# A change to a kernel

A Trainium2 kernel in raw Bass. Each change is traced through the code before it is run; then its result is given, and at the end why.

## The inputs

From the reference program:

~~~python
D_MODEL = 1024
BATCH = 1
SEQ = 256
DEPTH = 1
HEAD_DIM = 64
NSA_HEADS = 8
NSA_KV_HEADS = 2
NSA_GROUP = NSA_HEADS // NSA_KV_HEADS
SB_HEADS = 8
CMP_BLOCK = 32
CMP_STRIDE = 16
CMP_HIDDEN = HEAD_DIM
SEL_BLOCK = 64
SEL_TOPK = 16
WINDOW = 512
NSA_QBLOCK = 64
SB_QBLOCK = 128
N_BUCKETS = 32
MAX_DISTANCE = 128
D_FF = 4 * D_MODEL
EPS = 1e-6
FORCED_BONUS = 1e4
NEG_BLOCK = -1e9
NEG_LOGIT = -1e30
Q_A_W = NSA_HEADS * HEAD_DIM
KV_A_W = NSA_KV_HEADS * HEAD_DIM
GATE_A_W = NSA_HEADS * 3
SB_W = SB_HEADS * HEAD_DIM
IN_SPLITS = (Q_A_W, KV_A_W, KV_A_W, KV_A_W, KV_A_W, KV_A_W, KV_A_W, GATE_A_W, SB_W, SB_W, SB_W, D_MODEL, D_MODEL)
IN_WIDTH = Q_A_W + 6 * KV_A_W + GATE_A_W + 3 * SB_W + 2 * D_MODEL
MEM_LEN = 256
CHUNK = 128
SG_GROUPS = 8
SG_GROUP_DIM = 64
SG_WIDTH = SG_GROUPS * SG_GROUP_DIM
MLA_HEADS = 8
MLA_NOPE = 64
MLA_ROPE = 32
MLA_V = 64
MLA_QK = MLA_NOPE + MLA_ROPE
MLA_Q_RANK = 384
MLA_KV_RANK = 256
MLA_WIDTH = MLA_HEADS * MLA_V
MEM_HEADS = 4
COL_U = 0
def setup_inputs(seed=0):
    out = dict(first_inputs(seed))
    for name, value in second_inputs(seed + 1).items():
        if name != "x":
            out[name + "_2"] = value
    return out
def setup_inputs(seed=0):
    import zlib
    import numpy as np
    out = dict(_drawn_inputs(seed))
    spreads = {}
    factors = {'rel_bias': 3.27,
     'norm1_g': 8.0,
     'norm2_g': 5.325,
     'cmp_k_w1': 3.374,
     'cmp_k_w2': 3.211,
     'q_norm_g': 8.0,
     'k_norm_g': 8.0,
     'ffn1_norm_2': 2.901,
     'mix_norm_2': 2.846,
     'b_gate_2': 21.573,
     'sg_ln_g_2': 39.058,
     'sg_ln_b_2': 64.0,
     'mla_cq_norm_2': 8.0,
     'mla_ckv_norm_2': 8.0,
     'mla_q_norm_2': 8.0,
     'mla_k_norm_2': 8.0,
     'mem_norm_2': 8.0,
     'mem_q_norm_2': 8.0,
     'mem_k_norm_2': 8.0,
     'ffn2_norm_2': 10.623,
     'sg_b_2': 6.536}
    for name, (base, spread) in spreads.items():
        noise = np.random.default_rng([zlib.crc32(name.encode()), seed]).standard_normal(out[name].shape)
        drawn = base * np.exp(spread * noise) if base else spread * noise
        out[name] = __import__('jax').numpy.asarray(drawn.astype(out[name].dtype))
    for name, factor in factors.items():
        out[name] = (out[name] * factor).astype(out[name].dtype)
    return out
~~~

## The kernel

This version passes the check below. Parts that the changes do not touch are left out, as marked.

~~~python
from contextlib import ExitStack
import numpy as np
import concourse.bass as bass
from concourse import mybir
F32 = mybir.dt.float32
F32R = mybir.dt.float32r
I32 = mybir.dt.int32
ACT = mybir.ActivationFunctionType
ALU = mybir.AluOpType
AX = mybir.AxisListType
P = 128
T = 256
TT = T // P
D = 1024
KD = D // P
HD = 64
# ... lines 17 to 20 left out
N_CMP = 15
# ... lines 22 to 35 left out
ADA_EARLY = 16
ADA_SB = (0, 2, 2, 2, 1, 2, 0, 0)
ADA_IN_KEYS, ADA_BEFORE_SB, ADA_IN_NSA, ADA_IN_UP, ADA_IN_MIX = 2, 5, (1, 3), (0, 2, 4), (0, 1, 2, 5, 6)
ADA_NSA = ADA_BEFORE_SB + sum(ADA_SB) + ADA_RING
ADA_UP = ADA_NSA + len(ADA_IN_NSA)
ADA_MIX = ADA_UP + len(ADA_IN_UP)
FIRST_BANKS = {"vsb0": 0, "vsb1": 1, "vsw0": 2, "vsw1": 2, "kc": 3, "vc": 3, "kb0": 4, "kb1": 4, "kb2": 5, "kb3": 5,
# ... lines 43 to 48 stand in the diff
PI_2 = 0.0019350051879882812
PI_3 = float(np.float32(TWO_PI - PI_1 - PI_2))
PI_LIMIT = 3.1415925
C_QA, C_KC, C_VC, C_KS, C_VS, C_KW, C_VW, C_GA, C_QB, C_KB, C_VB, C_MA, C_MB = (
    0, 512, 640, 768, 896, 1024, 1152, 1280, 1304, 1816, 2328, 2840, 3864)
D_U, D_V, D_CQ, D_CKV, D_KR, D_QM, D_GATE = 0, 512, 1024, 1408, 1664, 1696, 2208
def span(first, n=P):
    return list(range(first, first + n))
def rot(cols):
    half = len(cols) // 2
    return cols[half:] + cols[:half]
# ... lines 60 to 63 left out
def stream_chunks():
    out = []
    def stationary(name, cols, rows):
        for r in rows:
            out.append((name, r, cols))
# ... lines 69 to 72 left out
    full = [span(k * P) for k in range(KD)]
# ... lines 74 to 80 left out
    stationary("w_in", span(C_GA), full)
    for c in (C_KS, C_KW):
        stationary("w_in", span(c), full)
    for b in range(4):
        stationary("w_in", span(b * HD, HD) + span((4 + b) * HD, HD), full)
# ... lines 86 to 88 left out
    for c in (C_MA, C_MB):
        for b in range(KD):
            stationary("w_in", span(c + b * P), full)
    for m in range(KD):
        if m == 0:
            stationary("w_up_sb", span(m * P), half)
            stationary("mem_w_kv_2", span(m // 2 * P), full)
        stationary("w_up_nsa", span(m * P), [span(b * HD, HD) + span((4 + b) * HD, HD) for b in range(4)])
        if m:
            stationary("w_up_sb", span(m * P), half)
        if m and m % 2 == 0:
            stationary("mem_w_kv_2", span(m // 2 * P), full)
    for m in range(KD):
        stationary("w_out", span(m * P), full)
    moving("mem_w_kv_2", 512, 512, KD)
    for m in range(KF):
        stationary("mlp_w1", span(m * P), full)
    for m in range(KD):
        stationary("mlp_w2", span(m * P), [span(k * P) for k in range(KF)])
    def swiglu(gu, down):
        for m in range(KF2):
            stationary(gu, span(m * P), full)
            stationary(gu, span(DFF2 + m * P), full)
# ... lines 112 to 114 left out
    for b in range(3):
        stationary("w_in_2", span(D_CQ + b * P), full)
    for b in range(2):
        stationary("w_in_2", span(D_CKV + b * P), full)
    stationary("w_in_2", 4 * span(D_KR, 32), full)
    for b in range(4):
        stationary("w_in_2", span(D_QM + b * P), full)
# ... lines 122 to 146 left out
VECTORS = [("norm1_g", 8), ("norm2_g", 8), ("ffn1_norm_2", 8), ("mix_norm_2", 8), ("ffn2_norm_2", 8),
# ... lines 148 to 151 left out
AT = {}
_n = 0
for _name, _k in VECTORS:
    AT[_name] = _n
    _n += _k
N_COLS = _n
# ... lines 158 to 276 left out
ROW_X, ROW_MEM, ROW_1, ROW_2, ROW_3, ROW_4 = range(6)
def build(nc, stream, ada, c_d, x_t, mem_t, cols_d, mats_d, buckets_d, table_d, pos_d, cmp_w2_d,
# ... lines 279 to 281 left out
    with ExitStack() as ctx:
        def sb(name, shape, dt=F32):
            return ctx.enter_context(nc.sbuf_tensor(name, shape, dt))
        def sem(name):
            return ctx.enter_context(nc.semaphore(name))
# ... lines 287 to 305 left out
        ada_acc = sb_split("ada_acc", [P, 2, D])
# ... lines 307 to 309 left out
        cols = sb("cols", [P, N_COLS])
        half_bias = sb("half_bias", [P, 24])
# ... lines 312 to 314 left out
        body = sb_split("body", [P, 64, T])
# ... lines 316 to 320 left out
        bias = shared[:, 16:24, :]
        attn_a, attn_b = shared[:, 24:28, :], shared[:, 28:32, :]
        attn_c = bias[:, 0:4, :]
        k_squares = bias[:, 4:8, :]
        mem_hi, mem_lo = shared[:, 4:12, :], bias
        attn_a_lo1, attn_b_lo1 = pair_k[:, 0:4, :], pair_q[:, 4:8, :]
        attn_a_lo2, attn_c_lo2 = pair_q[:, 0:4, :], bias[:, 4:8, :]
        cmp_sb = attn_a[0:CMP_ROWS, 0, :].rearrange("p (w c) -> p w c", w=2)
        cmp_w2 = attn_a[:, 1, :].rearrange("p (w c) -> p w c", w=2)
        gates, merged = wide[:, 0:24, :], wide[:, 24:32, :]
# ... lines 331 to 349 left out
        buckets, bias_line, sg_b = lines[0:33, 0:512], lines[0:8, 512:1024], lines[0:1, :]
# ... lines 351 to 357 left out
        ada_flat = flat(ada_acc[:, :, :])
# ... lines 359 to 369 left out
        row_squares = turned[:, :, :, :].rearrange("p a b c -> p (a b c)").rearrange("p (k t) -> p k t", t=T)
        pos_i = sb("pos_i", [P, T], I32)
        rope_n = row_squares[:, 0:4, :]
        rope = ada_ring[:, 0, :].rearrange("p (b t) -> p b t", t=T)
        sg_w = ada_ring[:, 1, :].rearrange("p (g t) -> p g t", t=P)
        sg_ln = ada_ring[:, 2, :].rearrange("p (w f) -> p w f", w=2)
# ... lines 376 to 382 stand in the diff
        slot_split_by_pool = sem("slot_split_by_pool")
        ada_full = [sem(f"ada_full{i}") for i in range(ADA_RING)]
        ada_early_full = [sem(f"ada_early_full{i}") for i in range(len(spare))]
        ada_summed = sem("ada_summed")
        bank_full = [sem(f"bank_full{b}") for b in range(8)]
        bank_free = [sem(f"bank_free{b}") for b in range(8)]
        loaded = {n: sem(f"loaded_{n}") for n in ("c", "x", "x_end", "mem", "mem_end", "mem_back", "cols", "mats", "bias_in", "small", "pos", "sg", "bias")}
# ... lines 390 to 396 stand in the diff
        row_squares_ready, row_rinv_ready = sem("row_squares_ready"), sem("row_rinv_ready")
        row_gathering, row_gathered = sem("row_gathering"), sem("row_gathered")
        rinv_ready, normed = sem("rinv_ready"), sem("normed")
        u_normed, u_rounded, u_ready = sem("u_normed"), sem("u_rounded"), sem("u_ready")
        mod_ready, half_bias_ready = sem("mod_ready"), sem("half_bias_ready")
        gate_t_ready, tanh_ready = sem("gate_t_ready"), sem("tanh_ready")
        cmp_tanh_ready, cmp_rinv_ready, cmp_k_ready = sem("cmp_tanh_ready"), sem("cmp_rinv_ready"), sem("cmp_k_ready")
        sb_log_ready, softplus_ready, sb_logits_ready = sem("sb_log_ready"), sem("softplus_ready"), sem("sb_logits_ready")
        logits_ready, weights_raw, weights_ready = sem("logits_ready"), sem("weights_raw"), sem("weights_ready")
        merged_raw, merged_rounded, merged_ready = sem("merged_raw"), sem("merged_rounded"), sem("merged_ready")
        silu_ready = sem("silu_ready")
        gate_scaled, half_copied = sem("gate_scaled"), sem("half_copied")
# ... lines 409 to 412 left out
        mask_rounded = sem("mask_rounded")
        lines_cleared = sem("lines_cleared")
        hidden_raw, hidden_rounded, hidden_ready = sem("hidden_raw"), sem("hidden_rounded"), sem("hidden_ready")
        latent_ready, k_pe_ready = sem("latent_ready"), sem("k_pe_ready")
        rope_angle_ready, rope_ready = sem("rope_angle_ready"), sem("rope_ready")
        sg_var_ready, sg_dev_ready, sg_ln_ready = sem("sg_var_ready"), sem("sg_dev_ready"), sem("sg_ln_ready")
        sg_ready = sem("sg_ready")
        branches_added = sem("branches_added")
        gelu_ready, raw_gate_ready = sem("gelu_ready"), sem("raw_gate_ready")
        ones_ready = sem("ones_ready")
        act_step, dve_step = sem("act_step"), sem("dve_step")
        def full(eng, name):
            b, k = where[name]
            eng.wait_ge(bank_full[b], k + 1)
# ... lines 427 to 431 left out
        nth_split = {n: q for q, n in enumerate(split_slots)}
        first_of_pool = nth_split[next(i for i, c in enumerate(stream_chunks()) if c[0] == "w_in" and c[2] == span(C_MB)) // SLOT]
# ... lines 434 to 437 left out
        def gathered_blocks(row):
            return KD - 3 if row in (ROW_1, ROW_3) else KD - 1
        slot_at = {"x_ss": 0, **{f"u{k}": 2 * k for k in range(KD)}}
# ... lines 441 to 446 left out
        def splitter(split):
            at = {"next": 0}
            def ahead(name, reach=HALVES):
                while at["next"] < len(split_slots) and split_slots[at["next"]] < slot_at[name] + reach:
                    split(at["next"], split_slots[at["next"]])
                    at["next"] += 1
            return ahead
        def bank(name):
            return psum[where[name][0]]
        def free(ins, name):
            ins.then_inc(bank_free[where[name][0]], 1)
        def mat(name):
            return mats[:, MAT[name], :]
        def col(name, i=0, rows=slice(0, P)):
            return cols[rows, AT[name] + i:AT[name] + i + 1]
        def chain(eng, s):
            n = [0]
            def step(ins):
                n[0] += 1
                ins.then_inc(s, 1)
                eng.wait_ge(s, n[0])
            return step
        def backwards(ap, last, n, by=1):
            (step, rows), *middle, (inner, _) = ap.ap
            return bass.AP(ap.tensor, ap.offset + last * inner, [[step, rows], *middle, [-by * inner, n]])
# ... lines 472 to 476 left out
        def _(sp):
# ... lines 478 to 487 left out
            for half, name in ((slice(0, 4), "x"), (slice(4, 8), "x_end")):
                sp.dma_start(x[:, half, :], x_t[:, half, :]).then_inc(loaded[name], 16)
            sp.dma_start(c_row, c_d).then_inc(loaded["c"], 16)
            sp.dma_start(cols[:, :], cols_d).then_inc(loaded["cols"], 16)
            sp.dma_start(buckets, buckets_d).then_inc(loaded["bias_in"], 16)
            sp.dma_start(table[:, :], table_d).then_inc(loaded["bias_in"], 16)
# ... lines 494 to 497 left out
            for k in range(RING // 2, KD):
                load_ada_early(k)
                if k + 1 == KD:
                    sp.dma_start(mats[:, 1:, :], mats_d[:, 1:, :]).then_inc(loaded["mats"], 16)
                for n in (2 * k, 2 * k + 1):
                    load_again(n)
                if k == KD // 2:
                    for half, name in ((slice(0, 4), "mem"), (slice(4, 8), "mem_end")):
                        sp.dma_start(mem_n[:, half, :], mem_t[:, half, :]).then_inc(loaded[name], 16)
            for n in range(FIRST_SLOTS, 3 * RING):
                load_again(n)
            sp.dma_start(cmp_w2, cmp_w2_d).then_inc(loaded["small"], 16)
            for e, rr in enumerate((LO, HI)):
                sp.dma_start(kc_ext.rearrange("p w h t -> p (w h) t")[rr, :, T - e:T - e + 32],
                             cmp_pos_d[rr, :].unsqueeze(1).to_broadcast([HD, 4, 32])).then_inc(loaded["small"], 16)
            sp.dma_start(pos_i[:, :], pos_d).then_inc(loaded["pos"], 16)
# ... lines 514 to 526 left out
        def _(pe):
            at = {"chunk": 0, "owed": 0, "squares": 0}
            def mm(out, lhs, rhs, start=False, stop=False):
                return nc.tensor.matmul(out, lhs, rhs, start=start, stop=stop, skip_group_check=True)
            def claim(name):
                b, k = where[name]
                if k:
                    pe.wait_ge(bank_free[b], k)
                return psum[b]
            def done(ins, name):
                ins.then_inc(bank_full[where[name][0]], 1)
                slot_at[name] = max(at["chunk"] - 1, 0) // SLOT
# ... lines 539 to 587 left out
            def project_first(name, rhs, rounded, ready, before, halfway=None):
                ps = claim(name)
                hi, lo = rhs
                chunk = at["chunk"]
# ... lines 592 to 604 left out
                done(ins, name)
            def project_first_two(names, rhs, rounded, ready, before, halfway=None):
                hi, lo = rhs
                ps, weights, chunks = [claim(n) for n in names], [], []
                for n in names:
                    chunks.append(at["chunk"])
                    slot_at[n] = chunks[-1] // SLOT
                    weights.append(take(KD))
                for part_of_k in (range(KD - 1), range(KD - 1, KD)):
                    for t, (w_hi, w_lo) in enumerate(weights):
# ... lines 615 to 621 left out
                for t, (w_hi, w_lo) in enumerate(weights):
# ... lines 623 to 630 left out
            def project_tokens(names, k, lhs, width, halfway=None, ready=None):
                ps = [claim(n) for n in names]
                hi, lo = lhs
                for i in range(k):
                    if halfway and i == k // 2:
                        halfway()
                    chunk = at["chunk"]
# ... lines 638 to 640 left out
                    for t in range(TT):
# ... lines 642 to 647 left out
                        if i == k - 1:
                            done(ins, names[t])
            def sum_squares(name, matrix, n=1):
                ps = claim("ss_" + name)
                for i in range(n):
                    q = at["squares"]
                    at["squares"] += 1
                    pe.wait_ge(squares_ready, q + 1)
                    ins = mm(ps[:, 0:T], mat(matrix), squares[:, q % SQ, :], i == 0, i == n - 1)
                done(ins, "ss_" + name)
            def sum_gathered(name, row):
                ps = claim(name)
                pe.wait_ge(row_gathered, row - ROW_1 + 1)
                n = gathered_blocks(row)
                mm(ps[:, 0:T], mat("ones"), row_squares[:, n - 1, :], True)
                for i in range(n, KD):
# ... lines 664 to 678 stand in the diff
                     bank(n)[:, 0:512 if n in ("vsb0", "vsb1") else T] for n in FIRST_BANKS}
            def opens(name):
                return name in ("vsb0", "vsb1", "vsw0", "kc", "kb0", "kb2", "qb0", "qb2")
            def first_tokens(names, k, w_hi, w_lo):
                for t, n in enumerate(names):
                    at_t = slice(t * P, (t + 1) * P)
# ... lines 685 to 687 left out
                    if k == KD - 1 and len(names) > 1 and n.startswith("vsb"):
                        done(ins, n)
# ... lines 690 to 694 left out
            def both_done(ins, k, a, b):
                if k == KD - 1:
                    ins.then_inc(bank_full[FIRST_BANKS[a]], 2)
                    slot_at[a] = slot_at[b] = (at["chunk"] - 1) // SLOT
            for n in FIRST_BANKS:
                if opens(n):
                    claim(n)
            for k in range(KD):
                chunk = at["chunk"]
                w_hi, w_lo = take(SLOT)
                pe.wait_ge(u_ready, ROW_X * KD + k + 1)
# ... lines 706 to 715 left out
                chunk = at["chunk"]
                w_hi, w_lo = take(SLOT)
                for i, (a, b) in enumerate((("kb0", "kb1"), ("kb2", "kb3"), ("qb0", "qb1"), ("qb2", "qb3"))):
# ... lines 719 to 727 left out
            ps = claim("mem_ss")
            pe.wait_ge(mem_summed, 3)
            done(mm(ps[:, 0:T], mat("ones"), mem_squares[:, 0, :], True, True), "mem_ss")
            project("kw", KD, u_parts)
            pe.wait_ge(loaded["mats"], 16)
# ... lines 733 to 736 left out
            pe.wait_ge(loaded["small"], 48)
            for w, n in enumerate("kv"):
# ... lines 739 to 742 left out
                ps = claim(name)
                for i in range(CMP_CHUNKS):
                    chunk = at["chunk"]
                    pair = take_plain()
                    for j in (2 * i, 2 * i + 1):
                        ins = mm(ps[0:CMP_ROWS, 0:HD], kc_windows[:, w, 2 * j:2 * j + 545:CMP_STRIDE],
                                 pair[:, j % 2 * HD:(j % 2 + 1) * HD], j == 0, j == 2 * CMP_CHUNKS - 1)
                    if i < CMP_CHUNKS - 1:
                        give_back(ins, chunk)
                done(ins, name)
            def cmp_turn():
                for w, n in enumerate("kv"):
# ... lines 755 to 881 left out
            pe.wait_ge(loaded["mem_back"], 32)
# ... lines 883 to 892 left out
            for m in range(KD):
                project(f"mix{m}", KD, (merged, merged_lo1), (lambda i: pe.wait_ge(merged_ready, i + 1)) if m == 0 else None)
# ... lines 895 to 1053 left out
        def _(pool):
# ... lines 1055 to 1058 left out
            at = {"q": first_of_pool, "gathered": 0}
# ... lines 1060 to 1067 left out
            pool.dma_start(bias_rows, bias_line).then_inc(bias_stored, 16)
# ... lines 1069 to 1071 left out
            pool.dma_start(bias, bass.AP(bias_rows.tensor, bias_rows.offset, [[1, P], [512, 8], [1, T]])
                           ).then_inc(loaded["bias"], 16)
# ... lines 1074 to 1079 left out
            pool.wait_ge(loaded["bias"], 16)
            for t, seen in enumerate((P // CMP_STRIDE - 1, N_CMP)):
                pool.tensor_copy(bias_cmp[:, :, t, 0:seen], backwards(bias, (seen - 1) * CMP_STRIDE, seen, CMP_STRIDE)).then_inc(lines_ready, 1)
# ... lines 1083 to 1090 left out
            def gather_squares(row, last, meanwhile=None):
                for i in range(1, gathered_blocks(row)):
                    split_slots_until(f"{last}{i}")
                    pool.wait_ge(row_squares_ready, row * KD + i + 1)
                    ins = pool.tensor_tensor(row_squares[:, i, :], row_squares[:, i - 1, :], row_squares[:, i, :], ALU.add)
                    if i < gathered_blocks(row) - 1:
                        at["gathered"] += 1
                        ins.then_inc(row_gathering, 1)
                        pool.wait_ge(row_gathering, at["gathered"])
                        if meanwhile:
                            meanwhile(i)
                ins.then_inc(row_gathered, 1)
                if meanwhile:
                    meanwhile(gathered_blocks(row) - 1)
# ... lines 1105 to 1107 left out
            pool.dma_start(R(mem_hi), mem_parts_kept[0]).then_inc(loaded["mem_back"], 16)
# ... lines 1109 to 1111 left out
            pool.dma_start(R(mem_lo), mem_parts_kept[1]).then_inc(loaded["mem_back"], 16)
            load_ada(ADA_UP, ADA_MIX)
            gather_squares(ROW_1, "mix", lambda i: load_ada(ADA_MIX + i - 1, ADA_MIX + i))
            split_slots_until("mem_v1")
            load_ada(ADA_MIX + gathered_blocks(ROW_1) - 1, 48 - ADA_EARLY)
            pool.wait_ge(ada_summed, 48)
            pool.dma_start(sg_w[:, :, :], sg_w_d).then_inc(loaded["sg"], 16)
            pool.dma_start(sg_ln[:, :, :], sg_ln_d).then_inc(loaded["sg"], 16)
            pool.memset(lines[:, :], 0.0).then_inc(lines_cleared, 1)
            pool.wait_ge(lines_cleared, 1)
            pool.dma_start(sg_b, sg_b_d).then_inc(loaded["sg"], 16)
            pool.wait_ge(loaded["sg"], 48)
            pool.affine_select(out=sg_w[:, :, :], in_=sg_w[:, :, :], compare_op=ALU.is_ge, fill=0.0, base=0,
                               pattern=[[0, 8], [1, P]], channel_multiplier=-1).then_inc(sg_w_ready, 1)
            for row, last in ((ROW_2, "w2_"), (ROW_3, "f1d"), (ROW_4, "mix2_")):
                gather_squares(row, last)
            split_slots_until("f2d7")
        @block.scalar
        def _(act):
            n_squares, n_rinv, n_row = [0], [0], [0]
            step = chain(act, act_step)
            a = nc.scalar.activation
            def round_slot(q, n):
# ... lines 1135 to 1137 left out
                a(R(slot_round(q)), slot_weights(n), ACT.Copy).then_inc(slot_rounded, 1)
            ahead = splitter(round_slot)
            def output(name, reach=HALVES):
                ahead(name, reach)
                full(act, name)
# ... lines 1143 to 1150 left out
            def inv_rms(name, width, last_reader):
# ... lines 1152 to 1154 left out
                free(a(log_ms[:, :], bank("ss_" + name)[:, 0:T], ACT.Ln, scale=1.0 / width, bias=col("eps")), "ss_" + name)
# ... lines 1156 to 1158 left out
                a(rinv[:, n % 2, :], log_ms[:, :], ACT.Exp, scale=-0.5).then_inc(rinv_ready, 1)
                act.wait_ge(rinv_ready, n + 1)
            def row_square(dst, src, ready=None):
                for i in range(KD):
                    if ready:
                        ready(i)
                    a(dst[:, i, :], src[:, i, :], ACT.Square).then_inc(row_squares_ready, 1)
            def row_inv(name, reach=HALVES):
                n_row[0] += 1
                output(name, reach)
                free(a(log_ms[:, :], bank(name)[:, 0:T], ACT.Ln, scale=1.0 / D, bias=col("eps")), name)
                evacuated(act, name)
                a(row_rinv[:, :], log_ms[:, :], ACT.Exp, scale=-0.5).then_inc(row_rinv_ready, 1)
                act.wait_ge(row_rinv_ready, n_row[0])
            def round_row(row, hi, lo):
                for i in range(KD):
                    act.wait_ge(u_normed, (row - (row > ROW_2)) * KD + i + 1)
# ... lines 1176 to 1183 stand in the diff
            def copy(dst, name, src=None, reach=HALVES, **kw):
                output(name, reach)
                free(a(dst, bank(name)[:, 0:T] if src is None else src, ACT.Copy, **kw), name)
            def spread_heads(dst, name):
                output(name)
                src = bank(name)[:, :].rearrange("p (b s d) -> p b s d", s=2, d=HD)
# ... lines 1190 to 1210 stand in the diff
                        a(mem_squares[:, i, :], mem_n[:, i, :], ACT.Square).then_inc(row_squares_ready, 1)
            act.wait_ge(zeros_ready, 3)
            for t in range(TT):
                output(f"vsw{t}")
            for t in range(TT):
                src = bank(f"vsw{t}")[:, t * T:(t + 1) * T].rearrange("p (r s d) -> p r s d", r=2, d=HD)
                a(vcat[:, t, :, 0, 0:HD], src[:, :, 0, :], ACT.Copy)
                free(a(vcat[:, t, :, 1, HD:P], src[:, :, 1, :], ACT.Copy), f"vsw{t}")
            for t in range(TT):
                spread_heads(pair_v[:, t, :, :], f"vsb{t}")
            for w, n in enumerate(("kc", "vc")):
                output(n)
                for h, own in enumerate((LO, HI)):
                    for e, rr in enumerate((LO, HI)):
                        ins = a(kc_ext[rr, w, h, 0:T - e], bank(n)[own, w * T + e:(w + 1) * T], ACT.Copy)
                free(ins, n)
            def key_blocks(first):
                for b in (first, first + 1):
                    output(f"kb{b}")
                    ps = bank(f"kb{b}")[:, b % 2 * T:(b % 2 + 1) * T]
                    a(pair_k[LO, 2 * b, :], ps[LO, :], ACT.Copy)
                    free(a(pair_k[HI, 2 * b + 1, :], ps[HI, :], ACT.Copy), f"kb{b}")
# ... lines 1233 to 1238 left out
            inv_rms("ks", HD, None)
            for b in range(4):
                square(f"qa{b}")
                inv_rms(f"qa{b - 1}" if b else "kw", HD, (lambda: taken((None, "ks", "kw", "qa0")[b])) if b else None)
                if b == 0:
                    round_row(ROW_MEM, mem_n, mem_n_lo)
            act.wait_ge(loaded["mats"], 16)
            a(ident_rounded[:, :], mat("ident"), ACT.Copy).then_inc(mask_rounded, 1)
            a(R(mat("not_before")), mat("not_before"), ACT.Copy).then_inc(mask_rounded, 1)
            for w, n in enumerate("kv"):
                copy(cmp_sb[:, w, :].rearrange("p (r c) -> p r c", r=2), f"cmp_hid_{n}",
                     bank(f"cmp_hid_{n}")[0:CMP_ROWS, 0:HD].unsqueeze(1).to_broadcast([CMP_ROWS, 2, HD]))
                if n == "k":
                    inv_rms("qa3", HD, lambda: taken("qa1"))
            def sb_log(h):
                output(f"sbz{h}")
                w = sbw[:, h % 2, :, :]
                step(a(w[:, 0, :], bank(f"sbz{h}")[:, 0:384], ACT.Abs))
                step(a(w[:, 0, :], w[:, 0, :], ACT.Exp, scale=-1.0))
                a(w[:, 1, :], w[:, 0, :], ACT.Ln, bias=1.0).then_inc(sb_log_ready, 1)
# ... lines 1259 to 1261 left out
            def exps(i, parts):
# ... lines 1263 to 1268 left out
                for k, (src, dst) in parts.items():
                    ins = a(dst, src, ACT.Exp, scale=-1.0 if i < 8 else 1.0, bias=stats[:, i % 2, 0, k:k + 1], accum_out=stats[:, i % 2, 1, k:k + 1])
                ins.then_inc(weights_raw, 1)
            def nsa_exp(i):
                w = nsa_weights[i % 2]
                at = [w[:, 0:128], w[:, 128:256], w[:, 256:512], w[:, 512:768], w[:, 768:768 + N_CMP], w[:, 784:784 + N_CMP]]
                exps(i, {k: (s, s) for k, s in enumerate(at)})
            act.wait_ge(mem_stored, 32)
            sb_log(0)
            for h in range(8):
                if h == 7:
                    nc.scalar.preload_act_table_set("exp_and_others")
                copy(gates[:, h, :], f"ma{h}", reach=HALVES if h else HALVES - 1)
                if h == 0:
                    nc.scalar.preload_act_table_set("exp_and_others")
                    for w, n in enumerate("kv"):
                        output(f"cmp_turn_{n}", HALVES - 1)
                        for s, rr in enumerate((LO, HI)):
                            ins = a(cmp_tanh[rr, w, 0:N_CMP], bank(f"cmp_turn_{n}")[rr, s * N_CMP:(s + 1) * N_CMP], ACT.Tanh, scale=0.5)
                        ins.then_inc(cmp_tanh_ready, 1)
                    output("ga_turn", HALVES - 1)
                    free(a(gate_tanh[:, :, :], bank("ga_turn")[:, 0:48].rearrange("p (t g) -> p t g", t=TT), ACT.Tanh, scale=0.5), "ga_turn")
                    nc.scalar.preload_act_table_set("natural_log_exp_and_others")
                if h == 1:
                    output("cmp_out_k")
                    a(cmp_k[:, 0, 0:N_CMP], bank("cmp_out_k")[:, 0:N_CMP], ACT.Copy)
# ... lines 1295 to 1298 left out
                    a(vcmp[0:N_CMP, 0, 0:HD], ps[0:N_CMP, 0:HD], ACT.Copy)
                    free(a(vcmp[0:N_CMP, 1, HD:P], ps[0:N_CMP, HD:P], ACT.Copy), "cmp_out_v")
                if h == 2:
                    output("ss_cmp")
                    free(a(cmp_k[:, 2, 0:N_CMP], bank("ss_cmp")[:, 0:N_CMP], ACT.Ln, scale=1.0 / HD, bias=col("eps")), "ss_cmp")
                    taken("ss_cmp")
                    a(cmp_k[:, 3, 0:N_CMP], cmp_k[:, 2, 0:N_CMP], ACT.Exp, scale=-0.5).then_inc(cmp_rinv_ready, 1)
# ... lines 1306 to 1310 left out
            for i in range(8):
                output(f"mb{i}")
                free(a(gates[:, 8 + i, :], bank(f"mb{i}")[:, 0:T], ACT.Tanh, scale=0.5), f"mb{i}")
                if i < 7:
                    nsa_exp(i + 1)
                for br, c in enumerate("sw"):
                    output(f"nsat{i}{c}")
                    ps = bank(f"nsat{i}{c}")
                    a(turned[:, i % 2, br, 0:384], ps[:, 0:384], ACT.Copy)
                    free(a(turned_c[0:N_CMP, i % 2, br, :], ps[0:N_CMP, 384:512], ACT.Copy), f"nsat{i}{c}")
                if i % 2 == 0:
                    taken(f"ma{i + 1}")
                    a(gates[:, i:i + 2, :], gates[:, i:i + 2, :], ACT.Tanh, scale=0.5).then_inc(tanh_ready, 1)
            def round_merged(before, lo, first=None, then=None):
                for m in range(KD):
# ... lines 1326 to 1330 left out
                    a(R(merged[:, m, :]), lo[:, m, :], ACT.Copy).then_inc(merged_rounded, 1)
# ... lines 1332 to 1335 left out
            def round_hidden(i):
                a(R(hidden[:, i, :]), hidden_lo[:, i, :], ACT.Copy).then_inc(hidden_rounded, 1)
            def memory_key_square(m):
                if m % 2 == 0:
                    square(f"mem_k{m // 2}")
            def memory_key_inv(m):
                b = m // 2
                if m % 2:
                    inv_rms(f"mem_k{b}", P, lambda: taken(f"mem_k{b - 2}" if b >= 2 else f"qa{b + 2}"))
            nc.scalar.preload_act_table_set("natural_log_exp_and_others")
# ... lines 1346 to 1352 stand in the diff
            def copy_half(dst, name):
                output(name)
                a(dst, bank(name)[:, T:2 * T], ACT.Copy).then_inc(half_copied, 1)
            for m in range(KF):
                output(f"w1_{m}")
                if m >= 2:
                    act.wait_ge(hidden_raw, m - 1)
# ... lines 1360 to 1368 left out
            def round_and_square(row, last, i, gain, after):
# ... lines 1370 to 1372 left out
                a(R(u[:, i, :]), x[:, i, :], ACT.Copy, scale=col(gain, i)).then_inc(u_rounded, 1)
                if after:
                    ahead(after)
                a(row_squares[:, i, :], x[:, i, :], ACT.Square).then_inc(row_squares_ready, 1)
            for i in range(KD):
                if i == 4:
                    nc.scalar.preload_act_table_set("natural_log_exp_and_others")
                round_and_square(ROW_2, "w2_", i, "ffn1_norm_2", None)
            row_inv("x2_ss")
            nc.scalar.preload_act_table_set("silu_and_others")
            def swiglu(p, before):
                for m in range(KF2):
# ... lines 1385 to 1394 left out
                    a(part[:, m % 2, :], part[:, m % 2, :], ACT.Silu).then_inc(silu_ready, 1)
# ... lines 1396 to 1403 left out
            def round_raw(i):
                taken(f"f1d{i}")
                a(R(raw[:, i, :]), x[:, i, :], ACT.Copy, scale=col("mix_norm_2", i)).then_inc(raw_rounded, 1)
# ... lines 1407 to 1411 left out
            nc.scalar.preload_act_table_set("natural_log_exp_and_others")
# ... lines 1413 to 1415 left out
            def latent_block(i, name, gain, k):
                square(name)
                free(a(latent[:, i, :], bank(name)[:, 0:T], ACT.Copy, scale=col(gain, k)), name)
# ... lines 1419 to 1471 left out
            a(sg_stat[:, :, 9], sg_stat[:, :, 8], ACT.Exp, scale=-0.5).then_inc(sg_dev_ready, 1)
# ... lines 1473 to 1487 left out
            act.wait_ge(half_bias_ready, 1)
            def two_gates(first):
                for g in (first, first + 1):
                    output(f"gate{g}")
                    free(a(gates[:, g, :], bank(f"gate{g}")[:, 0:T], ACT.Tanh, scale=0.5, bias=half_bias[:, g:g + 1]), f"gate{g}")
            attend(0)
            for i in range(12):
                if i < 10:
                    two_gates(2 * i + RAW_GATES)
                if i < RAW_GATES:
                    taken(f"gate{i}")
                    a(gates[:, i, :], gates[:, i, :], ACT.Tanh, scale=0.5, bias=half_bias[:, i:i + 1]).then_inc(raw_gate_ready, 1)
# ... lines 1500 to 1506 left out
            nc.scalar.preload_act_table_set("natural_log_exp_and_others")
# ... lines 1508 to 1510 left out
            nc.scalar.preload_act_table_set("silu_and_others")
# ... lines 1512 to 1515 left out
        def _(dve):
            v = nc.vector
            step = chain(dve, dve_step)
# ... lines 1519 to 1526 left out
            def output(name):
                ahead(name)
                full(dve, name)
# ... lines 1530 to 1532 left out
            def split_output(hi, lo, name):
                output(name)
                step(v.tensor_copy(R(hi), bank(name)[:, 0:T]))
# ... lines 1536 to 1541 left out
            def normalise(name, outs, gain, rows=(slice(0, P),)):
                ahead("ss_" + name)
                r = take_rinv()
                for out, rr in zip(outs, rows):
                    ins = v.scalar_tensor_tensor(out=out, in0=bank(name)[rr, 0:T], scalar=col(gain, 0, rr), in1=r[rr, :],
                                                 op0=ALU.mult, op1=ALU.mult)
                free(ins, name)
            def norm_row(hi, lo, src, gain, row, shift=None, meanwhile=None):
                dve.wait_ge(row_rinv_ready, row + 1)
                for i in range(KD):
                    v.scalar_tensor_tensor(out=lo[:, i, :], in0=src[:, i, :], scalar=gain[:, i:i + 1], in1=row_rinv[:, :],
                                           op0=ALU.mult, op1=ALU.mult).then_inc(u_normed, 1)
                if meanwhile:
                    meanwhile()
                for i in range(KD):
                    dve.wait_ge(u_rounded, row * KD + i + 1)
                    if shift is None:
                        ins = v.tensor_tensor(R(lo[:, i, :]), lo[:, i, :], R(hi[:, i, :]), ALU.subtract)
                    else:
                        ins = v.scalar_tensor_tensor(out=R(lo[:, i, :]), in0=lo[:, i, :], scalar=shift[:, i:i + 1],
                                                     in1=R(hi[:, i, :]), op0=ALU.add, op1=ALU.subtract)
                    ins.then_inc(u_ready, 1)
            def gains(name):
# ... lines 1565 to 1571 stand in the diff
                n_ada[0] += 1
                dve.wait_ge(ada_full[n % ADA_RING], 16 * (n // ADA_RING + 1))
                ada_sum(ada_ring[:, n % ADA_RING, :], 2 + n // KD, n % KD)
                if n == KD - 1:
                    dve.wait_ge(ada_summed, ADA_EARLY + KD)
                    v.tensor_scalar(mod[:, ada_part(2)], mod[:, ada_part(2)], 0.5, None, ALU.mult).then_inc(mod_ready, 1)
                if n == 3 * KD - 1:
                    dve.wait_ge(ada_summed, ADA_EARLY + 3 * KD)
# ... lines 1580 to 1590 stand in the diff
                    ada_sum(spare[e % len(spare)], j, k)
            def scaled(k):
                scale = mod[:, KD + k:KD + k + 1]
                dve.wait_ge(ada_summed, 2 * k + 1)
                step(v.scalar_tensor_tensor(out=scale, in0=scale, scalar=1.0, in1=col("norm1_g", k), op0=ALU.add, op1=ALU.mult))
                dve.wait_ge(row_rinv_ready, ROW_X + 1)
                v.scalar_tensor_tensor(out=u_lo[:, k, :], in0=x[:, k, :], scalar=scale, in1=row_rinv[:, :],
                                       op0=ALU.mult, op1=ALU.mult).then_inc(u_normed, 1)
            def low_part_of_u(i):
# ... lines 1600 to 1605 stand in the diff
                ahead(f"u{k}", 1)
                low_part_of_u(k)
                ahead(f"u{k}", 2)
                if k < KD - 1:
                    sum_early(k + 1)
                    scaled(k + 1)
            dve.wait_ge(row_squares_ready, (ROW_MEM + 1) * KD)
            for i, n in enumerate((4, 2, 1)):
                v.tensor_tensor(mem_squares[:, 0:n, :], mem_squares[:, 0:n, :], mem_squares[:, n:2 * n, :], ALU.add).then_inc(mem_summed, 1)
                dve.wait_ge(mem_summed, i + 1)
            for b in range(4):
                ahead("vsw0", 3 + b // 2)
                full(dve, f"qb{b}")
                free(v.tensor_scalar(pair_q[:, b, :], bank(f"qb{b}")[:, b % 2 * T:(b % 2 + 1) * T], HD ** -0.5, None, ALU.mult), f"qb{b}")
# ... lines 1620 to 1623 left out
            def key_norms(n, off):
# ... lines 1625 to 1627 left out
                for s, rr in enumerate((LO, HI)):
                    for first, dst in ((0, off), (P, late)):
                        ins = v.scalar_tensor_tensor(out=kcat[rr, s, dst:dst + P], in0=bank(n)[rr, first:first + P],
                                                     scalar=col("k_slc_norm" if n == "ks" else "k_win_norm", 0, rr),
                                                     in1=r[rr, first:first + P], op0=ALU.mult, op1=ALU.mult)
                free(ins, n)
            dve.wait_ge(zeros_ready, 3)
            def both_keys():
                key_norms("ks", 0)
                key_norms("kw", P)
            norm_row(mem_n, mem_n_lo, mem_n, gains("mem_norm_2"), ROW_MEM, None, both_keys)
            for b in range(4):
# ... lines 1640 to 1645 stand in the diff
                dve.wait_ge(sb_log_ready, h + 1)
                w = sbw[:, h % 2, :, :]
                step(v.scalar_tensor_tensor(out=w[:, 2, :], in0=bank(f"sbz{h}")[:, 0:384], scalar=0.0, in1=w[:, 1, :],
                                            op0=ALU.max, op1=ALU.add))
                v.tensor_tensor(w[:, 2, 0:P], w[:, 2, 0:P], before, ALU.mult)
                v.tensor_tensor(w[:, 2, T:T + P], w[:, 2, T:T + P], before, ALU.mult).then_inc(softplus_ready, 1)
            softplus(0)
            for h in range(8):
                if h == 0:
                    for w, n in enumerate("kv"):
# ... lines 1656 to 1658 left out
                        step(v.tensor_scalar(th, th, 0.5, 0.5, ALU.mult, ALU.add))
                        for s, rr in enumerate((LO, HI)):
# ... lines 1661 to 1664 left out
                    step(v.tensor_scalar(gate_tanh[:, :, :], gate_tanh[:, :, :], 0.5, 0.5, ALU.mult, ALU.add))
                    for t in range(TT):
                        g = gate_tanh[:, t, :].rearrange("p (h r) -> p h r", r=3)
                        v.tensor_copy(gate_t[:, :, 2 * t:2 * t + 2], g[:, :, 1:3])
                        v.tensor_scalar(gate_t[:, :, 4 + t], g[:, :, 0], col("sees_a_block", t), None, ALU.mult).then_inc(gate_t_ready, 1)
                if h == 2:
                    ahead("ss_cmp")
                    dve.wait_ge(cmp_rinv_ready, 1)
                    for s, rr in enumerate((LO, HI)):
                        ins = v.scalar_tensor_tensor(out=kcat[rr, s, T:T + N_CMP], in0=cmp_k[rr, 0, 0:N_CMP],
                                                     scalar=col("k_cmp_norm", 0, rr), in1=cmp_k[rr, 3, 0:N_CMP],
# ... lines 1676 to 1683 left out
            def nsa_logits(i):
                h = i // 2 + 4 * (i % 2)
                w, st = nsa_weights[i % 2], stats[:, i % 2, :, :]
                if i >= 2:
                    full(dve, f"nsat{i - 2}w")
                def add(at, ps, b, k):
                    n = b.shape[1]
                    return v.tensor_tensor_reduce(out=w[:, at:at + n], in0=ps, in1=b, scale=-HD ** -0.5, scalar=-NEG, op0=ALU.add, op1=ALU.min,
                                                  accum_out=st[:, 0, k:k + 1])
                own, all_keys = backwards(bias[:, h, :], P - 1, P), backwards(bias[:, h, :], T - 1, T)
                full(dve, f"nsa{i}b")
                ps = bank(f"nsa{i}b")
                add(T, ps[:, 0:T], all_keys, 2)
                free(add(2 * T, ps[:, T:2 * T], all_keys, 3), f"nsa{i}b")
                full(dve, f"nsa{i}a")
                ps = bank(f"nsa{i}a")
                add(0, ps[:, 0:P], own, 0)
                add(P, ps[:, P:T], own, 1)
                add(768, ps[:, T:T + N_CMP], bias_cmp[:, h, 0, :], 4)
                free(add(784, ps[:, 272:272 + N_CMP], bias_cmp[:, h, 1, :], 5), f"nsa{i}a")
            def scale_weights(i, n, parts, gate=None):
                dve.wait_ge(weights_raw, i + 1)
                st = stats[:, i % 2, :, :]
                step(v.tensor_scalar(st[:, 2, 0:n], st[:, 1, 0:n], 1e-30, None, ALU.max))
                step(v.reciprocal(st[:, 3 if gate is None else 2, 0:n], st[:, 2, 0:n]))
                if gate is not None:
                    step(v.tensor_tensor(st[:, 3, 0:n], st[:, 2, 0:n], gate, ALU.mult))
                for k, p in enumerate(parts):
# ... lines 1712 to 1717 left out
            dve.wait_ge(loaded["bias"], 16)
# ... lines 1719 to 1736 left out
            def rest_of_merged(n, m, lo):
                dve.wait_ge(merged_rounded, n + 1)
                v.tensor_tensor(R(lo[:, m, :]), lo[:, m, :], R(merged[:, m, :]), ALU.subtract).then_inc(merged_ready, 1)
# ... lines 1740 to 1742 left out
            for m in range(KD):
# ... lines 1744 to 1751 left out
                v.tensor_tensor(merged_lo1[:, m, :], merged_lo1[:, m, :], part[:, m % 2, :], ALU.add).then_inc(merged_raw, 1)
# ... lines 1753 to 1777 left out
            def rope_steps():
                dve.wait_ge(loaded["pos"], 16)
# ... lines 1780 to 1826 left out
            def add_and_split(last, gate, gain, row, reach_later=False):
                def low_part(i):
                    dve.wait_ge(u_rounded, row * KD + i + 1)
# ... lines 1830 to 1855 left out
            def swiglu(p, row, before):
                dve.wait_ge(row_rinv_ready, row + 1)
# ... lines 1858 to 1911 left out
            v.tensor_tensor(kr[:, 1, :], kr[:, 1, :], part[:, 0, :], ALU.add).then_inc(k_pe_ready, 1)
# ... lines 1913 to 1945 left out
            def sg_norm():
                ahead("su3")
                dve.wait_ge(sg_dev_ready, 1)
                dve.wait_ge(loaded["sg"], 48)
                for t in range(TT):
# ... lines 1951 to 1953 left out
                    v.tensor_tensor(s, s, sg_ln[:, 1, :], ALU.add).then_inc(sg_ln_ready, 1)
            def logits(i):
# ... lines 1956 to 1958 left out
                if i < 8:
# ... lines 1960 to 1962 left out
                    scale = 96 ** -0.5
# ... lines 1964 to 2008 left out
            def add_branch(m):
                taken(f"br_b{m}")
                v.tensor_tensor(merged_lo2[:, m, :], merged_lo2[:, m, :], part[:, m % 2, :], ALU.add).then_inc(branches_added, 1)
# ... lines 2012 to 2039 left out
            for m in range(KD):
                gate_branch(part[:, m % 2, :], 2 * KD + m, f"br_c{m}", False)
                evacuated(dve, f"br_c{m}")
                v.tensor_tensor(merged_lo2[:, m, :], merged_lo2[:, m, :], part[:, m % 2, :], ALU.add).then_inc(merged_raw, 1)
# ... lines 2044 to 2050 left out
def lay_out(a):
# ... lines 2052 to 2058 left out
    src = dict(sq)
    for n in ("cmp_k_w1", "cmp_v_w1"):
        pairs = sq[n].reshape(2 * CMP_CHUNKS, P, HD)
        src[n] = np.concatenate([pairs[0::2], pairs[1::2]], axis=2)
# ... lines 2063 to 2065 left out
    for i, (name, rows, cols) in enumerate(chunks):
# ... lines 2067 to 2084 left out
    cols = np.concatenate([np.asarray(vec[n], np.float32).reshape(c, P) for n, c in VECTORS]).T
# ... lines 2086 to 2110 left out
~~~

## The check

Each version is built for the chip and then run in the instruction-level simulator with its race detector on. The run must end, and the outputs must be finite and agree with the reference within bounds. A version can fail by a data race, a semaphore race, a deadlock, NaN or inf, wrong values, a read of memory that it has not written, or a refusal by the build. The simulator fills memory that was never written with NaN and refuses most reads of bytes that still belong to an earlier tile.

## Change 1, to the kernel above

~~~diff
--- before.py
+++ after.py
@@ -43,6 +43,8 @@
                "qb0": 6, "qb1": 6, "qb2": 7, "qb3": 7}
 BEFORE_FIRST = {"x_ss": 0, "bias": 1}
 FIRST_SLOTS = 16
+X_ALONE = 3
+X_ADDS = ((3, 4), (5, 6), (4, 6), (6, 7))
 BIG = 12582912.0
 TWO_PI = 6.283185307179586
 PI_1 = 6.28125
@@ -376,7 +378,7 @@
         spare = [ada_ring[:, i, :] for i in range(ADA_RING)]
         spare += [flat(bias[:, 0:4, :]), flat(bias[:, 4:8, :]), flat(attn_b), flat(qa[:, :, :]), flat(mem_v[:, :, :])]
         spare += [flat(pair_q[:, 4 * i:4 * i + 4, :]) for i in range(2)]
-        c_row, c_tanh = ada_acc[:, 0, :], ada_acc[:, 1, :]
+        c_row, c_silu = ada_acc[:, 0, :], ada_acc[:, 1, :]
         sg_stat = sb("sg_stat", [P, TT, 12])
         slot_full = [sem(f"slot_full{i}") for i in range(RING)]
         slot_used, slot_rounded, slot_split = sem("slot_used"), sem("slot_rounded"), sem("slot_split")
@@ -390,7 +392,7 @@
         mem_stored, mem_summed = sem("mem_stored"), sem("mem_summed")
         bias_stored, bias_cmp_filled = sem("bias_stored"), sem("bias_cmp_filled")
         stored = sem("stored")
-        c_tanh_ready = sem("c_tanh_ready")
+        c_silu_ready, x_squares_added = sem("c_silu_ready"), sem("x_squares_added")
         zeros_ready, lines_ready, sg_w_ready = sem("zeros_ready"), sem("lines_ready"), sem("sg_w_ready")
         squares_ready, k_squares_ready = sem("squares_ready"), sem("k_squares_ready")
         raw_rounded, raw_ready = sem("raw_rounded"), sem("raw_ready")
@@ -664,15 +666,14 @@
                     pe.wait_ge(row_squares_ready, row * KD + i + 1)
                     ins = mm(ps[:, 0:T], mat("ones"), row_squares[:, i, :], stop=i == KD - 1)
                 done(ins, name)
-            def sum_row(name, row, src):
-                ps = claim(name)
-                for i in range(KD):
-                    pe.wait_ge(row_squares_ready, row * KD + i + 1)
-                    ins = mm(ps[:, 0:T], mat("ones"), src[:, i, :], i == 0, i == KD - 1)
-                done(ins, name)
             u_parts, hidden_parts, mem_parts = (u, u_lo), (hidden, hidden_lo), (mem_hi, mem_lo)
             pe.wait_ge(ones_ready, 1)
-            sum_row("x_ss", ROW_X, merged)
+            ps = claim("x_ss")
+            for i in range(X_ALONE):
+                pe.wait_ge(row_squares_ready, ROW_X * KD + i + 1)
+                mm(ps[:, 0:T], mat("ones"), merged[:, i, :], i == 0)
+            pe.wait_ge(x_squares_added, len(X_ADDS))
+            done(mm(ps[:, 0:T], mat("ones"), merged[:, KD - 1, :], stop=True), "x_ss")
             pe.wait_ge(loaded["bias_in"], 32)
             done(mm(claim("bias")[0:8, 0:512], table[:, :], buckets[:, :], True, True), "bias")
             first = {n: bank(n)[:, T:2 * T] if n in ("vsw1", "vc", "kb1", "kb3", "qb1", "qb3") else
@@ -1176,8 +1177,8 @@
                     a(R(hi[:, i, :]), lo[:, i, :], ACT.Copy).then_inc(u_rounded, 1)
             def shift_row(row, shift, meanwhile=None):
                 for i in range(KD):
-                    if meanwhile and i in (2, 6):
-                        ahead(meanwhile, i // 6)
+                    if meanwhile and i == 6:
+                        ahead(meanwhile, 3)
                     act.wait_ge(u_normed, (row - (row > ROW_2)) * KD + i + 1)
                     a(R(u[:, i, :]), u_lo[:, i, :], ACT.Identity,
                       bias=mod[:, shift * 8 + i:shift * 8 + i + 1]).then_inc(u_rounded, 1)
@@ -1190,21 +1191,23 @@
                 dst = dst.rearrange("p (b s) c -> p b s c", s=2)
                 a(dst[:, :, 0, 0:HD], src[:, :, 0, :], ACT.Copy)
                 free(a(dst[:, :, 1, HD:P], src[:, :, 1, :], ACT.Copy), name)
-            nc.scalar.preload_act_table_set("exp_and_others")
+            nc.scalar.preload_act_table_set("silu_and_others")
             act.wait_ge(loaded["x"], 16)
             row_square(merged, x, lambda i: act.wait_ge(loaded["x_end"], 16) if i == KD // 2 else None)
             act.wait_ge(loaded["c"], 16)
-            a(c_tanh, c_row, ACT.Tanh, scale=0.5).then_inc(c_tanh_ready, 1)
+            a(c_silu, c_row, ACT.Silu).then_inc(c_silu_ready, 1)
             nc.scalar.preload_act_table_set("natural_log_exp_and_others")
             act.wait_ge(loaded["cols"], 16)
             row_inv("x_ss", 0)
-            full(act, "bias")
-            free(a(bias_line, bank("bias")[0:8, :], ACT.Copy, scale=HD ** 0.5), "bias")
             for k in range(KD):
-                ahead(f"u{k}", 2)
+                ahead(f"u{k}", 1)
                 act.wait_ge(u_normed, ROW_X * KD + k + 1)
                 act.wait_ge(ada_summed, 2 * k + 2)
                 a(R(u[:, k, :]), u_lo[:, k, :], ACT.Identity, bias=mod[:, k:k + 1]).then_inc(u_rounded, 1)
+                if k == 0:
+                    full(act, "bias")
+                    free(a(bias_line, bank("bias")[0:8, :], ACT.Copy, scale=HD ** 0.5), "bias")
+                ahead(f"u{k}", 2)
                 if k >= KD // 2:
                     for i in (2 * k - KD, 2 * k + 1 - KD):
                         act.wait_ge(loaded["mem" if i < KD // 2 else "mem_end"], 16)
@@ -1346,7 +1349,8 @@
             round_merged(0, merged_lo1, memory_key_inv, memory_key_square)
             row_square(row_squares, x, lambda i: taken(f"mix{i}"))
             row_inv("x1_ss")
-            shift_row(ROW_1, 3)
+            ahead("mem_v0", 2)
+            shift_row(ROW_1, 3, "mem_v0")
             for t in range(TT):
                 copy(mem_v[:, t, :], f"mem_v{t}", bank(f"mem_v{t}")[:, :])
             nc.scalar.preload_act_table_set("silu_and_others")
@@ -1565,7 +1569,7 @@
                 return cols[:, AT[name]:AT[name] + KD]
             def ada_sum(w, j, c):
                 at = j * KD + c
-                v.tensor_tensor_reduce(out=w, in0=w, in1=c_row, scale=0.5, scalar=col("ada_b", at), op0=ALU.mult, op1=ALU.add,
+                v.tensor_tensor_reduce(out=w, in0=w, in1=c_silu, scale=1.0, scalar=col("ada_b", at), op0=ALU.mult, op1=ALU.add,
                                        accum_out=mod[:, at:at + 1]).then_inc(ada_summed, 1)
             def ada_step():
                 n = n_ada[0]
@@ -1580,11 +1584,12 @@
                     v.scalar_tensor_tensor(out=mod[:, ada_part(4)], in0=mod[:, ada_part(4)], scalar=1.0, in1=gains("norm2_g"),
                                            op0=ALU.add, op1=ALU.mult).then_inc(mod_ready, 1)
             v.memset(mat("ones"), 1.0).then_inc(ones_ready, 1)
-            dve.wait_ge(loaded["cols"], 16)
-            v.tensor_scalar(half_bias[:, :], cols[:, AT["b_gate_2"]:AT["b_gate_2"] + 24], 0.5, None, ALU.mult).then_inc(half_bias_ready, 1)
-            dve.wait_ge(loaded["c"], 16)
-            dve.wait_ge(c_tanh_ready, 1)
-            step(v.scalar_tensor_tensor(out=c_row, in0=c_tanh, scalar=1.0, in1=c_row, op0=ALU.add, op1=ALU.mult))
+            for n, (i, j) in enumerate(X_ADDS):
+                dve.wait_ge(row_squares_ready, ROW_X * KD + max(i, j) + 1)
+                if n >= 2:
+                    dve.wait_ge(x_squares_added, n)
+                v.tensor_tensor(merged[:, j, :], merged[:, i, :], merged[:, j, :], ALU.add).then_inc(x_squares_added, 1)
+            dve.wait_ge(c_silu_ready, 1)
             def sum_early(k):
                 for e, j in ((2 * k, 1), (2 * k + 1, 0)):
                     dve.wait_ge(ada_early_full[e % len(spare)], 16 * (e // len(spare) + 1))
@@ -1600,6 +1605,7 @@
                 dve.wait_ge(u_rounded, ROW_X * KD + i + 1)
                 v.scalar_tensor_tensor(out=R(u_lo[:, i, :]), in0=u_lo[:, i, :], scalar=mod[:, i:i + 1], in1=R(u[:, i, :]),
                                        op0=ALU.add, op1=ALU.subtract).then_inc(u_ready, 1)
+            dve.wait_ge(loaded["cols"], 16)
             sum_early(0)
             scaled(0)
             for k in range(KD):
@@ -1640,6 +1646,7 @@
                 if b < ADA_BEFORE_SB - ADA_IN_KEYS:
                     ada_step()
                 normalise(f"qa{b}", [qa[:, b, :]], "q_norm")
+            v.tensor_scalar(half_bias[:, :], cols[:, AT["b_gate_2"]:AT["b_gate_2"] + 24], 0.5, None, ALU.mult).then_inc(half_bias_ready, 1)
             before = mat("before")
             def softplus(h):
                 ahead(f"sbz{h}")
~~~

### Trace

1. The hunks, in order.
- Constants X_ALONE = 3 and X_ADDS = ((3,4),(5,6),(4,6),(6,7)).
- `c_tanh` (ada_acc[:, 1, :]) is renamed `c_silu`; `c_row` stays ada_acc[:, 0, :].
- Semaphore `c_tanh_ready` becomes `c_silu_ready`; `x_squares_added` is new.
- PE: `sum_row` is removed. The x_ss group is now merged[0..2] plus merged[7], in bank 0.
- ACT `shift_row`: `meanwhile` fires only at i == 6, with reach 3.
- ACT start: Silu replaces Tanh, the "bias" evacuation (bank 1) moves inside k == 0, and the second slot of each k is rounded after u[k].
- ACT, row 1: `ahead("mem_v0", 2)` is added, and `shift_row` gets "mem_v0".
- DVE `ada_sum`: in1 becomes c_silu, scale 1.0.
- DVE start: four adds in merged; the half_bias write, the waits on cols and c, and the c_row combine are removed.
- DVE: the cols wait returns before `sum_early(0)`, and half_bias is written after the qa loop.

2. Do the adds cover each square once? Add 0: m4 = s3+s4. Add 1: m6 = s5+s6. Add 2: m6 = m4+m6 = s3..s6. Add 3: m7 = m6+s7 = s3..s7. PE adds s0, s1, s2 and m7, so all eight occur once. Flags: i = 0 has start True, i = 1 and 2 have it False, and the last call has start False by the default of `mm` and stop True. There is one start in bank 0, so the written bits stay set for the accumulation.

3. Are the adds ordered behind ACT's squares? ROW_X = 0, so the waits on `row_squares_ready` are max(i,j)+1 = 5, 7, 7, 8. ACT is a strict FIFO and increments on each Square, so count 5 covers squares 3 and 4, 7 covers 5 and 6, and 8 covers 7. Each add reads only blocks within its count.

4. Are the adds ordered among themselves? The Trainium skill's VectorE page warns that a same-engine read after write needs a semaphore. Adds 0 and 1 touch {3,4} and {5,6}, which are disjoint. Add 2 reads m4 and m6 after `x_squares_added` >= 2; only adds 0 and 1 have been issued, so 2 means both. Add 3 reads m6 after >= 3, which needs add 2. PE waits for 4, all the adds. Each count has one way to be reached, so no semaphore race. The output overwrites in1 over the same range, and both SBUF inputs span all partitions from 0, so they start in one quadrant.

5. Can DVE overwrite something PE still reads? PE reads blocks 0, 1 and 2 alone and block 7 only after count 4; DVE writes 4, 6 and 7. The removed PE waits up to 8 are implied by count 4, since add 3 waited for 8. Later ACT work follows `row_inv("x_ss")`, whose bank is full only after the last matmul. This closes.

6. Is the silu algebra right? Before: c_row = (1 + tanh(c/2))·c with scale 0.5, equal to c·sigmoid(c). Now: silu(c) with scale 1.0. These agree. The table preloaded is "silu_and_others", used elsewhere for `ACT.Silu`; Square is a cheap filler function, and `natural_log_exp_and_others` is loaded before Ln and Exp.

7. Who writes c_silu before its read? `a(c_silu, c_row, ACT.Silu).then_inc(c_silu_ready, 1)` follows `act.wait_ge(loaded["c"], 16)`. DVE waits for `c_silu_ready` 1 before any `ada_sum`. DVE no longer reads c_row in the printed code, so its dropped wait on c is harmless. `ada_b` and `norm1_g` columns are read after `dve.wait_ge(loaded["cols"], 16)`, which stands before `sum_early(0)`.

8. c_silu must now live in ada_acc[:, 1, :] until 48 sums are done, where that half was free earlier before. Does anything write there meanwhile? `ada_flat = flat(ada_acc[:, :, :])` exists, and its uses at lines 359 to 369 are left out. Nothing printed writes that half before the 48th sum. This remains unseen.

9. Can moving the bias evacuation block the start? PE issues x_ss, then bias into bank 1, then claims vsb1, which waits for bank_free[1] >= 1. ACT frees it after u[0] is rounded. That needs u_normed 1 and ada_summed 2, from DVE `sum_early(0)` and `scaled(0)`. Those need early ada loads, c_silu and `row_rinv_ready` 1; the last comes from ACT after x_ss alone. None needs vsb1, so there is no cycle. The bias matmul needs bias_in 32, and SP issues those loads right after cols. ACT waits for bank_full[1] >= 1, and the next increment of that bank needs the free, so the wait is unambiguous.

10. Does the new rounding order cross DVE? At k = 0 ACT rounds slot 0 by `ahead("u0", 1)`, rounds u[0], evacuates bias, then rounds slot 1. DVE does `ahead("u0", 1)` for slot 0, waits for u_rounded 1, then takes slot 1 and does `scaled(1)`. At k = 4 slot 8 is rounded before u[4] and slot 9 after; DVE's low part of 8 comes before its wait for u_rounded 5 and that of 9 after. At k = 7 the slots are 14 and 15. At each k ACT's u_normed wait asks for `scaled(k)`, which DVE issues after slots below 2k only, all rounded by then. The two sequences interleave in the same order, so no wait points backwards. The bodies of `round_slot` and of the DVE split are left out.

11. Can the mem loads at k = 4 deadlock? SP's load of mem stands behind slots 8 and 9, which need PE to release earlier slots. PE releases them once bias is freed at k = 0 and u_ready 3 arrives. ACT waits for mem only after both `ahead` calls of k = 4. Closed.

12. Is `slot_at["mem_v0"]` known, and does ACT wait on itself? The PE block is traced first and `done` stores the key. The reaches are 2, then 3 at i == 6. The PE work for mem_v uses mem_hi and mem_lo behind `loaded["mem_back"]` 32, not the u being shifted. Pool finishes `gather_squares(ROW_1)` before x1_ss exists and then runs `split_slots_until("mem_v1")`. Slots up to mem_v0's, split by DVE, can be consumed while ACT waits. The value of HALVES is left out; the later `copy(mem_v0)` uses reach HALVES. Rounding earlier supplies DVE sooner.

13. Do other `shift_row` callers suffer? Printed calls with `meanwhile`: only row 1. The changed condition alters only when slots are rounded, and the splitter's `next` counter keeps each slot once.

14. half_bias: written after the qa loop, with cols already awaited by DVE. ACT reads it after `act.wait_ge(half_bias_ready, 1)` in the second layer. DVE had one increment before and has one now. Closed.

15. Nothing printed fails. The riskiest new access is add 2's read of merged[4] and merged[6], closed by `dve.wait_ge(x_squares_added, n)` with n = 2. The longer life of ada_acc[:, 1, :] is the remaining doubt, followed by the unseen splitter waits. The forecast is a pass.

Verdict before the run: it passes the check (chance of passing: 83 in 100).

### Result

The version passed the check. It also gave the right result on a Trainium2 chip.

## Why change 1 passed

A near version failed with a data race:

~~~text
RaceCondition: Single-core race (core 0)
READ(body) without proper synchronization with prior op WRITE(body) which is DVE instruction #2, but this READ is only synchronized with DVE instructions through #0.
Prior Instruction I-10636 : DVE TensorTensor wait:S[row_squares_ready]>=5 out=[dt.float32@body_set+15360:[[16384, 128], [1, 256]]] in=[dt.float32@body_set+15104:[[16384, 128], [1, 256]], dt.float32@body_set+15360:[[16384, 128], [1, 256]]] op=AluOpType.add  update:S[x_squares_added]++1
[cut]
~~~

From that version to this one:

~~~diff
--- before.py
+++ after.py
@@ -1587,7 +1587,7 @@
             for n, (i, j) in enumerate(X_ADDS):
                 dve.wait_ge(row_squares_ready, ROW_X * KD + max(i, j) + 1)
+                if n >= 2:
+                    dve.wait_ge(x_squares_added, n)
                 v.tensor_tensor(merged[:, j, :], merged[:, i, :], merged[:, j, :], ALU.add).then_inc(x_squares_added, 1)
-                if (i, j) in X_ADDS[2:]:
-                    dve.wait_ge(x_squares_added, n + 1)
             dve.wait_ge(c_silu_ready, 1)
             def sum_early(k):
~~~

The chained adds in `merged` were the easiest place to break. Add 0 writes block 4 and add 1 writes block 6. Add 2, pair `(4, 6)`, reads both, and add 3 reads block 6 again. DVE queue order does not make such a read safe. The VectorE skill page states that the DRAIN between two ops does not make a same-engine read after write safe and that AWS's compiler treats one as needing a semaphore, and the race detector asks for one here.

Here `if n >= 2: dve.wait_ge(x_squares_added, n)` stands before the add. Count 2 means adds 0 and 1 are complete, and count 3 means add 2 is too.

The near version waited for `n + 1` after the adds in `X_ADDS[2:]`. That covered add 3, but add 2 went out with no wait on adds 0 and 1. The message names the prior write as the add whose wait is `row_squares_ready`>=5 and whose output starts 256 elements after its first input, which is add 0. The cut message does not print the reader, but the repair shows that it is add 2 reading `merged[:, 4, :]`: the lines that differ newly put a wait before add 2 alone, since add 3 was already covered. The wait of that add on `row_squares_ready` orders it only behind ACT.

PE waits for `len(X_ADDS)`, which is 4, before reading block 7. The chip gave the right result in its run.

The trace in hindsight. Step 4 decided it: it asked whether the adds are ordered among themselves and closed on count 2 before add 2 and count 3 before add 3. Step 6 calls Square "a cheap filler function", which is partly a guess: the ScalarE page names relu, copy, identity and abs as fillers, not Square. The pass removes the open doubts of steps 8, 10 and 12 for this version: the longer life of `ada_acc[:, 1, :]`, the left-out splitter bodies, and the earlier rounding for "mem_v0". Step 11 also leaned on the left-out loading code.

To carry over. When a reduction is rewritten as chained in-place VectorE adds, check for each add that a semaphore wait or an explicit drain stands before it and covers every earlier add whose output it reads; a wait or drain placed after it protects only later ones.
